# A change to a kernel

A Trainium2 kernel in raw Bass. Each change is traced through the code before it is run; then its result is given, and at the end why.

## The inputs

From the reference program:

~~~python
D_MODEL = 1024
BATCH = 1
SEQ = 512
DEPTH = 2
DEC_BATCH = 1
DEC_SEQ = 32
PAST_LEN = 256
CHUNK = 64
Q_BLOCK = 128
HEAD_DIM = 64
N_DIFF_HEADS = D_MODEL // 256
N_SB_HEADS = D_MODEL // 128
N_FOX_HEADS = D_MODEL // HEAD_DIM
DIFF_W = N_DIFF_HEADS * 2 * HEAD_DIM
SB_W = N_SB_HEADS * HEAD_DIM
FOX_W = N_FOX_HEADS * HEAD_DIM
ROPE_DIM = HEAD_DIM // 4
ROPE_THETA = 500000.0
N_EXPERTS = 16
N_GROUPS = 4
EXPERTS_PER_GROUP = N_EXPERTS // N_GROUPS
TOP_K = 2
D_EXPERT = D_MODEL // 2
N_EVEN = (DEPTH + 1) // 2
N_ODD = DEPTH // 2
FORGET_BIAS_INIT = 3.0
EPS = 1e-6
kernel_name = 'hybrid_stream_diff_sb_fox_moe_step'
_drawn_inputs = setup_inputs
def setup_inputs(seed: int = 0) -> dict:
    key = jax.random.key(seed)
    ks = iter(jax.random.split(key, 40))
    def nrm(shape, scale=1.0):
        return jax.random.normal(next(ks), shape, jnp.float32) * scale
    D = D_MODEL
    return {
        'x_prompt': nrm((BATCH, SEQ, D)),
        'x_sample': nrm((DEC_BATCH, DEC_SEQ, D)),
        'c_prompt': nrm((BATCH, D)),
        'c_sample': nrm((DEC_BATCH, D)),
        'cache_diff_k': nrm((N_EVEN, DEC_BATCH, PAST_LEN, N_DIFF_HEADS, 2 * HEAD_DIM)),
        'cache_diff_v': nrm((N_EVEN, DEC_BATCH, PAST_LEN, N_DIFF_HEADS, 2 * HEAD_DIM)),
        'cache_sb_k': nrm((N_EVEN, DEC_BATCH, PAST_LEN, N_SB_HEADS, HEAD_DIM)),
        'cache_sb_v': nrm((N_EVEN, DEC_BATCH, PAST_LEN, N_SB_HEADS, HEAD_DIM)),
        'cache_fox_k': nrm((N_ODD, DEC_BATCH, PAST_LEN, N_FOX_HEADS, HEAD_DIM)),
        'cache_fox_v': nrm((N_ODD, DEC_BATCH, PAST_LEN, N_FOX_HEADS, HEAD_DIM)),
        'cache_fox_logf': jax.nn.log_sigmoid(FORGET_BIAS_INIT + nrm((N_ODD, DEC_BATCH, PAST_LEN, N_FOX_HEADS))),
        'w_ada': nrm((DEPTH, D, 6 * D), 0.5 * D ** -0.5),
        'b_ada': nrm((DEPTH, 6 * D), 0.02),
        'norm_mix': 1.0 + nrm((DEPTH, D), 0.02),
        'norm_ffn': 1.0 + nrm((DEPTH, D), 0.02),
        'w_in_even': nrm((N_EVEN, D, 3 * DIFF_W + 3 * SB_W), D ** -0.5),
        'w_out_even': nrm((N_EVEN, DIFF_W + SB_W, D), (DIFF_W + SB_W) ** -0.5),
        'diff_lq1': nrm((N_EVEN, HEAD_DIM), 0.1),
        'diff_lk1': nrm((N_EVEN, HEAD_DIM), 0.1),
        'diff_lq2': nrm((N_EVEN, HEAD_DIM), 0.1),
        'diff_lk2': nrm((N_EVEN, HEAD_DIM), 0.1),
        'diff_subln': 1.0 + nrm((N_EVEN, 2 * HEAD_DIM), 0.02),
        'w_in_odd': nrm((N_ODD, D, 3 * FOX_W + N_FOX_HEADS), D ** -0.5),
        'b_forget': FORGET_BIAS_INIT + nrm((N_ODD, N_FOX_HEADS), 0.1),
        'w_out_odd': nrm((N_ODD, FOX_W, D), FOX_W ** -0.5),
        'w_router': nrm((D, N_EXPERTS), D ** -0.5),
        'b_router': nrm((N_EXPERTS,), 0.01),
        'w_gate': nrm((DEPTH, N_EXPERTS, D, D_EXPERT), D ** -0.5),
        'w_up': nrm((DEPTH, N_EXPERTS, D, D_EXPERT), D ** -0.5),
        'w_down': nrm((DEPTH, N_EXPERTS, D_EXPERT, D), D_EXPERT ** -0.5),
        'norm_final': 1.0 + nrm((D,), 0.02),
    }
def setup_inputs(seed=0):
    import zlib
    import numpy as np
    out = dict(_drawn_inputs(seed))
    spreads = {}
    factors = {}
    for name, (base, spread) in spreads.items():
        noise = np.random.default_rng([zlib.crc32(name.encode()), seed]).standard_normal(out[name].shape)
        drawn = base * np.exp(spread * noise) if base else spread * noise
        out[name] = __import__('jax').numpy.asarray(drawn.astype(out[name].dtype))
    for name, factor in factors.items():
        out[name] = (out[name] * factor).astype(out[name].dtype)
    return out
~~~

## The kernel

This version passes the check below. Parts that the changes do not touch are left out, as marked.

~~~python
from contextlib import ExitStack
import numpy as np
import concourse.bass as bass
from concourse import mybir
F32 = mybir.dt.float32
F32R = mybir.dt.float32r
BF16 = mybir.dt.bfloat16
I32 = mybir.dt.int32
ALU = mybir.AluOpType
ACT = mybir.ActivationFunctionType
X = mybir.AxisListType.X
P = 128
D = 1024
KD = D // P
SEQ, DEC, PAST = 512, 32, 256
NT = SEQ // P
TILES = NT + 1
TOK = SEQ + DEC
HD = 64
N_DIFF, N_SB, N_FOX = D // 256, D // 128, D // HD
QKV = 3 * D
CB = 512
NE, NG, EPG = 16, 4, 4
DE = D // 2
KE = DE // P
# ... lines 26 to 30 left out
HT_LEN = KD * TOK + P - DEC
def rows(t):
    return P if t < NT else DEC
def group(t):
    return 0 if t < NT else 1
# ... lines 36 to 48 left out
def encoder_step(nc, a, out, rope_dram):
    ctx = ExitStack()
    with ctx:
# ... lines 52 to 61 left out
        def r32(ap):
            return bass.AP(tensor=rounded[ap.tensor.name], offset=ap.offset, ap=ap.ap)
# ... lines 64 to 69 left out
        hT_flat = sb_both("hT", [P, HT_LEN])
        arena = sb_both("arena", [P, TILES * QKV])
        ring = sb_both("ring", [P, 3, KD * CB])
        bc_at = -(-nc.sbuf_base // 32) * 32
        bc = sb("bc", [P, 4, 2, D])
# ... lines 75 to 78 left out
        G1, A2, B2, G2 = range(4)
# ... lines 80 to 117 left out
        bank = [ctx.enter_context(nc.psum_tensor(f"bank{i}", [P, 512], F32)) for i in range(8)]
        hT = hT_flat[:, 0:KD * TOK].rearrange("p (k c) -> p k c", k=KD)
        hT2_flat = work[:, 0:HT_LEN]
# ... lines 121 to 200 left out
        def rest_sync(sp):
# ... lines 202 to 211 left out
            sp.dma_start(rope[0:DEC, NT, :, :].rearrange("p a b -> p (a b)"),
                         rope_dram[SEQ:TOK, :]).then_inc(g["load_rope"], 16)
            sp.dma_start(logf[:, 4:6, :], a["cache_fox_logf"][0, 0].rearrange("(t p) h -> p t h", p=P)).then_inc(g["load_rope"], 16)
        AD = sems("ada", "w0", "w1", "bias", "mv", "row", "spread", "shift", "stored", "mix", "ffn", "out")
# ... lines 216 to 224 left out
        def ada_bias(sp, l, c, b):
            sp.wait_ge(AD["stored"], 16 * c)
            sp.dma_start(ada_row[:, :], a["b_ada"][l, bass.ds(b * CB, CB)].partition_broadcast(2)).then_inc(AD["bias"], 16)
        def ada_store_before(sp, l, c, b):
            sp.wait_ge(AD["row"], c)
            sp.dma_start(mod_rows[l, :, bass.ds((b - 1) * CB, CB)], ada_row[:, :]).then_inc(AD["stored"], 16)
# ... lines 231 to 255 left out
        def ada_sync(sp):
            for c in range(4):
# ... lines 258 to 264 left out
                if c == 2:
                    sp.dma_start(pre_row, a["b_ada"][0, 0:4 * CB].partition_broadcast(2)).then_inc(AD["bias"], 64)
# ... lines 267 to 275 left out
        def norm_load(sp, l):
            sp.dma_start(normg, a["norm_mix"][l, :].partition_broadcast(P)).then_inc(AD["mix"], 16)
# ... lines 278 to 283 left out
        def ada_pe(pe):
            pe.sem_inc(AD["w0"], 48)
            pe.sem_inc(AD["w1"], 48)
# ... lines 287 to 310 left out
        def ada_act(act):
# ... lines 312 to 315 left out
            for c in range(2):
                for grp in range(2):
                    n = (P, DEC)[grp]
                    act.wait_ge(AD["spread"], 2 * c + grp + 1)
                    act.activation(mod1[0:n, 0, grp, CB * c:CB * c + CB], spread_bank(c, grp)[0:n, :], ACT.Copy).then_inc(AD["shift"], 1)
            act.wait_ge(g["load_rest"], 64)
            act.activation(r32(wf[:, 0, :]), wf[:, 1, :], ACT.Copy).then_inc(g["const"], 1)
            phase_end("act", act)
        def ada_dve(dve):
            def gain(c):
                for grp in range(2):
                    n = (P, DEC)[grp]
                    dve.wait_ge(AD["spread"], 2 * c + grp + 1)
                    cc = slice(CB * (c - 2), CB * (c - 1))
# ... lines 330 to 333 left out
            for c in range(4):
                dve.wait_ge(AD["mv"], 2 * c + 2)
                dve.wait_ge(AD["bias"], 64)
                ada_rows(dve, pre_row[:, CB * c:CB * c + CB], bank[c]).then_inc(AD["row"], 1)
            dve.wait_ge(AD["mix"], 16)
# ... lines 339 to 353 left out
        TILE_ORDER = (NT, 0, 1, 2, 3)
# ... lines 355 to 367 left out
        def row_gains(dve, l):
            s, o = NORM, 2 * l
            dve.wait_ge(AD["mix"], 16 + 80 * l)
            for grp in range(2):
                scale = scale_shift(f"norm_mix{l}", NT * grp)[0]
                dve.scalar_tensor_tensor(out=scale, in0=scale, scalar=1.0, in1=normg[0:(P, DEC)[grp], :],
                                         op0=ALU.add, op1=ALU.mult).then_inc(s["gain"], 1)
            dve.wait_ge(s["gain"], 2 * o + 2)
        def row_scale(dve, l, j):
# ... lines 377 to 379 left out
            dve.scalar_tensor_tensor(out=h_rows[0:r, t, :], in0=x[0:r, t, :], scalar=rstd[0:r, t:t + 1],
                                     in1=scale_shift(f"norm_mix{l}", t)[0], op0=ALU.mult, op1=ALU.mult).then_inc(s["scaled"], 1)
# ... lines 382 to 391 left out
        def row_high(act, l, j):
            s, o = NORM, 2 * l
            for half in range(2):
                act.wait_ge(s["tr"], 10 * o + 2 * j + half + 1)
                act.activation(r32(row_part(hT, j, half)), row_turned(j, half), ACT.Copy).then_inc(s["ev_a"], 1)
# ... lines 397 to 458 left out
        def split_product(acc, rows_hi, rows_lo, w_hi, w_lo, first, last):
            nc.tensor.matmul(acc, rows_hi, w_hi, start=first, stop=False)
            nc.tensor.matmul(acc, rows_hi, w_lo, start=False, stop=False)
            return nc.tensor.matmul(acc, rows_lo, w_hi, start=False, stop=last)
        def tile_cols(flat, k, t):
            c = TOK * k + P * t
            return r32(flat[:, c:c + P])
        NB, BW = 8, 3 * P
# ... lines 467 to 469 left out
        FU = sems("fu", "raw0", "raw1", "hi", "lo", "mm", "smp", "ev_a", "ev_v", "ev_s")
# ... lines 471 to 477 left out
        mix_flat = arena[:, 10624:10624 + HT_LEN]
        mixT = mix_flat[:, 0:KD * TOK].rearrange("p (k c) -> p k c", k=KD)
        def fuse_load(sp, l, b):
            g_b = NB * l + b
            if b >= 1:
                sp.wait_ge(FU["lo"], 4 * g_b)
                sp.wait_ge(FU["smp"], g_b)
            if l == 1:
                w = a["w_in_odd"][0][:, 0:QKV].rearrange("(k p) (s c) -> p k s c", p=P, s=3)
                c0 = P * b
            else:
                w = a["w_in_even"][0][:, 3 * CB * (b // N_DIFF):3 * CB * (b // N_DIFF + 1)].rearrange("(k p) (s c) -> p k s c", p=P, s=3)
                c0 = P * (b % N_DIFF)
            for h in range(2):
                dst = fu_raw[:, 4 * BW * h:4 * BW * (h + 1)].rearrange("p (k s c) -> p k s c", k=4, s=3)
                for k in range(4):
                    sp.dma_start(dst[:, k, :, :], w[:, 4 * h + k, :, c0:c0 + P]).then_inc(FU[f"raw{h}"], 16)
        def fuse_high(act, l, b, q):
            g_b = NB * l + b
            act.wait_ge(FU[f"raw{q // 2}"], 64 * g_b + 64)
            if b >= 2:
                act.wait_ge(FU["mm"], NT * (g_b - 1))
            c = slice(2 * BW * q, 2 * BW * (q + 1))
            act.activation(r32(fu_hi[b % 2][:, c]), fu_raw[:, c], ACT.Copy).then_inc(FU["hi"], 1)
        def fuse_low(dve, l, b, q):
            dve.wait_ge(FU["hi"], 4 * (NB * l + b) + q + 1)
            c = slice(2 * BW * q, 2 * BW * (q + 1))
            dve.tensor_tensor(r32(fu_lo[b % 2][:, c]), fu_raw[:, c], f32(fu_hi[b % 2][:, c]), ALU.subtract).then_inc(FU["lo"], 1)
        def fuse_product(pe, l, n, k0, k1):
# ... lines 507 to 514 left out
            hi, lo = r32(by_row(fu_hi[b % 2])), r32(by_row(fu_lo[b % 2]))
            for k in range(k0, k1):
                if t == 0 and k % 2 == 0:
                    pe.wait_ge(FU["lo"], 4 * (NB * l + b) + k // 2 + 1)
                last = split_product(bank[n % 2][:, 0:BW], tile_cols(hT_flat, k, t), tile_cols(hT2_flat, k, t),
                                     hi[:, k, :], lo[:, k, :], k == 0, k == KD - 1)
            if k1 == KD:
                last.then_inc(FU["mm"], 1)
# ... lines 523 to 532 left out
        def fuse_rows_out(eng, l, n):
# ... lines 534 to 536 left out
            elif t % 2 == 0:
# ... lines 538 to 551 left out
        def fuse_rows_free(eng, l, b):
# ... lines 553 to 556 left out
            elif b - 2 < N_DIFF:
# ... lines 558 to 561 left out
        def fuse_rows_act(act, l, n):
            b, t = n // TILES, n % TILES
            if n < NB * TILES and t in (0, 2):
                act.wait_ge(FU["mm"], NT * (NB * l + b) + t + 1)
                fuse_rows_free(act, l, b)
                act.activation(fu_rows[b % 2][:, t, :], bank[n % 2][:, 0:BW], ACT.Copy).then_inc(FU["ev_a"], 1)
        def fuse_rows_dve(dve, l, n):
            b, t = n // TILES, n % TILES
            if n < NB * TILES and t in (1, 3):
                dve.wait_ge(FU["mm"], NT * (NB * l + b) + t + 1)
                fuse_rows_free(dve, l, b)
# ... lines 573 to 578 stand in the diff
            c = 0
            for src, r in tiles:
                last = nc.tensor.transpose(out_bank[0:np_, c:c + r], src, ident[0:r, 0:r])
                c += r
# ... lines 583 to 587 left out
        F0 = sems("f0", "past0", "past1", "lam", "rope_self", "roped", "tr", "tr_ev", "o_ev")
        DF = sems("df", "s", "m", "e", "self_v", "w", "pt", "pt_ev", "pv", "sq", "ss", "self_a", "rs", "normed")
        SB = sems("sb", "z", "self_a", "e", "sp", "r", "tri", "w", "pv")
        f0_qT = arena[:, 3840:3840 + TOK]
# ... lines 592 to 605 left out
        def even_sync(sp):
# ... lines 607 to 611 left out
            def chunk_rest(c):
                if 4 < c <= 12:
                    ada_store_before(sp, 0, c, c)
                elif c > 12:
# ... lines 616 to 618 left out
                elif c < 16:
# ... lines 620 to 635 left out
        def even_pool(pool):
            heads = lambda n: a["cache_" + n][0, 0].rearrange("(t p) h d -> p t (h d)", p=P)
            def past(i):
                n, c0 = ("diff" if i < N_DIFF else "sb"), P * (i % N_DIFF)
                if i >= 2:
                    pool.wait_ge(F0["tr"], 3 * (i - 2) + 3)
# ... lines 642 to 645 left out
                pool.dma_start(f0_pk[i % 2], heads(n + "_k")[:, :, c0:c0 + P]).then_inc(F0[f"past{i % 2}"], 16)
                pool.dma_start(f0_pv[i % 2], heads(n + "_v")[:, :, c0:c0 + P]).then_inc(F0[f"past{i % 2}"], 16)
            def store(b):
                prompt_rows_out(pool, b)
                sample_rows_out(pool, b)
                if b < N_DIFF:
                    pool.wait_ge(F0["roped"], 2 * b + 2)
# ... lines 653 to 655 left out
                for n, c0 in zip(names, (P, 2 * P)):
                    pool.dma_start(out[n + "_p"][0, 0, :, d, :].rearrange("(t p) h d -> p t (h d)", p=P),
                                 fu_rows[b % 2][:, 0:NT, c0:c0 + P]).then_inc(out_sems[f"kv0_{b % 2}"], 16)
                    pool.dma_start(out[n + "_s"][0, 0, :, d, :].rearrange("p h d -> p (h d)"),
                                 fu_rows[b % 2][0:DEC, NT, c0:c0 + P]).then_inc(out_sems[f"kv0_{b % 2}"], 16)
# ... lines 661 to 684 left out
        def even_pe(pe):
# ... lines 686 to 690 left out
            def turn_q_k(i):
                if i >= 1:
                    unit_free(TILES * i - 2)
                if i < N_DIFF:
                    pe.wait_ge(F0["roped"], 2 * i + 1)
                else:
                    prompt_rows_out(pe, i)
                for n in range(2):
                    transpose_to(fx_bank(TILES * i, n), [(fu_rows[i % 2][:, t, P * n:P * n + P], P) for t in range(NT)],
                                 P).then_inc(F0["tr"], 1)
            def turn_rest(i):
                if i < N_DIFF:
                    pe.wait_ge(F0["roped"], 2 * i + 2)
                else:
                    sample_rows_out(pe, i)
                pe.wait_ge(F0[f"past{i % 2}"], 32 * (i // 2) + 32)
# ... lines 707 to 709 left out
                transpose_to(bank[7], [(f0_pk[i % 2][:, 0, :], P), (f0_pk[i % 2][:, 1, :], P), (new[0:DEC, NT, P:2 * P], DEC),
                                       (new[0:DEC, NT, 0:P], DEC)], P).then_inc(F0["tr"], 1)
            def first(u):
                i, t = u // TILES, u % TILES
                if t == 0:
                    pe.wait_ge(F0["tr_ev"], 3 * i + 3)
# ... lines 716 to 744 left out
            def out_free(u):
                i, t = u // TILES, u % TILES
                if t == 0 and i >= 1:
                    pe.wait_ge(F0["o_ev"], 2 * i)
                elif t == NT:
                    pe.wait_ge(F0["o_ev"], 2 * i + 1)
            def diff_values(u):
                i, t = u // TILES, u % TILES
                r, c0 = rows(t), P * (t % NT)
# ... lines 754 to 806 left out
            def sb_values(u):
# ... lines 808 to 812 left out
                if t < NT:
                    for h in range(2):
                        half, v0 = slice(HD * h, HD * h + HD), 2 * P + HD * h
                        last = nc.tensor.matmul(bank[6][half, P * j:SEQ], new[:, j, v0:v0 + HD], f0_pt[h][:, 0:SEQ - P * j],
                                                start=t == 0, stop=t == NT - 1, skip_group_check=True)
                else:
                    for n in range(3):
                        for h in range(2):
                            half, v0 = slice(HD * h, HD * h + HD), HD * h
# ... lines 822 to 835 left out
            def norm_sum(m):
                pe.wait_ge(DF["sq"], m + 1)
                if m < N_DIFF:
                    pe.wait_ge(F0["tr_ev"], 3 * (m + N_DIFF) + 3)
# ... lines 840 to 849 left out
            for u in range(UNITS):
                i, t = u // TILES, u % TILES
                n = u + TILES + 1
                if t == NT:
                    if i + 1 < NB:
                        turn_q_k(i + 1)
                    second(u)
# ... lines 857 to 864 stand in the diff
                else:
                    first(u + 1)
                    k = 4 if t == 0 else 2
# ... lines 868 to 870 left out
                        fuse_product(pe, 0, n, 0, k)
                    second(u)
                    if t == NT - 1:
# ... lines 874 to 879 stand in the diff
                    elif t == 0:
                        norm_sum(i - N_DIFF)
                    elif t == 1 and i == NB - 1:
                        norm_sum(N_DIFF)
                    elif t == 2:
# ... lines 885 to 892 left out
        def even_act(act):
# ... lines 894 to 958 left out
            def q_out(i):
                act.wait_ge(F0["tr"], 3 * i + 1)
                if i >= 1:
                    scores_done(i)
                act.activation(f0_qT[:, 0:SEQ], fx_bank(TILES * i, 0)[:, :], ACT.Copy, scale=HD ** -0.5).then_inc(F0["tr_ev"], 1)
            def late_out(i):
                act.wait_ge(F0["tr"], 3 * i + 3)
                act.activation(f0_kT[:, SEQ:SEQ + PAST + DEC], bank[7][:, 0:PAST + DEC], ACT.Copy)
                act.activation(f0_qT[:, SEQ:TOK], bank[7][:, PAST + DEC:PAST + 2 * DEC], ACT.Copy,
                               scale=HD ** -0.5).then_inc(F0["tr_ev"], 1)
            def norm_square(m):
                if m < N_DIFF:
                    act.wait_ge(F0["o_ev"], 2 * m + 1)
                    if m >= 1:
                        act.wait_ge(DF["normed"], m)
                    act.activation(df_sq, mixT[:, m, 0:SEQ], ACT.Square).then_inc(DF["sq"], 1)
                else:
                    act.wait_ge(F0["o_ev"], 2 * N_DIFF)
                    act.activation(df_sq_s.rearrange("p (h c) -> p h c", c=DEC), mixT[:, 0:N_DIFF, SEQ:TOK], ACT.Square).then_inc(DF["sq"], 1)
# ... lines 978 to 983 left out
            act.activation(lam[:, 0:2], lam[:, 0:2], ACT.Exp).then_inc(F0["lam"], 1)
# ... lines 985 to 1000 left out
            for u in range(UNITS):
# ... lines 1002 to 1007 left out
                if t < NT:
# ... lines 1009 to 1014 left out
                    elif t == 0 and i == NB - 1:
                        norm_square(N_DIFF)
                    elif t == 1:
# ... lines 1018 to 1026 stand in the diff
                    second(u)
                    if i + 1 < NB:
                        late_out(i + 1)
                    if N_DIFF - 1 <= i < NB - 1:
                        norm_square(i + 1 - N_DIFF)
            phase_end("act", act)
        def even_dve(dve):
# ... lines 1034 to 1040 left out
            def diff_weights(u):
# ... lines 1042 to 1046 left out
                dve.tensor_scalar(small[0:r, o + 5:o + 6], small[0:r, o + 5:o + 6], lam[0:r, 2:3], None, ALU.mult)
                lk.do(dve.tensor_scalar(p[0:r, 0, 0:n], p[0:r, 0, 0:n], small[0:r, o + 4:o + 5], None, ALU.mult))
                dve.scalar_tensor_tensor(out=p[0:r, 0, 0:n], in0=p[0:r, 1, 0:n], scalar=small[0:r, o + 5:o + 6],
                                         in1=p[0:r, 0, 0:n], op0=ALU.mult, op1=ALU.add).then_inc(DF["w"], 1)
# ... lines 1051 to 1063 left out
            def rope_rows(b, t0, nt, r):
# ... lines 1065 to 1070 left out
                rl.step(dve.tensor_tensor(t1, x1, cos, ALU.mult))
                rl.step(dve.tensor_tensor(t2, x2, sin, ALU.mult))
                rl.step(dve.tensor_tensor(t3, x2, cos, ALU.mult))
                rl.do(dve.tensor_tensor(t4, x1, sin, ALU.mult))
                dve.tensor_tensor(x1, t1, t2, ALU.subtract)
                dve.tensor_tensor(x2, t3, t4, ALU.add).then_inc(F0["roped"], 1)
                dve.wait_ge(F0["roped"], 2 * b + 1 + (t0 == NT))
# ... lines 1078 to 1083 left out
            def k_out(i):
                dve.wait_ge(F0["tr"], 3 * i + 2)
# ... lines 1086 to 1090 left out
                dve.tensor_copy(f0_kT[:, 0:SEQ], fx_bank(TILES * i, 1)[:, :]).then_inc(F0["tr_ev"], 1)
            def mixed(i, late):
# ... lines 1093 to 1097 left out
                if late:
                    dve.tensor_copy(mixT[:, i, SEQ:TOK], bank[6][:, 0:DEC]).then_inc(F0["o_ev"], 1)
                else:
                    dve.tensor_copy(mixT[:, i, 0:SEQ], bank[6][:, :]).then_inc(F0["o_ev"], 1)
            def norm_apply(m):
# ... lines 1103 to 1105 left out
                else:
                    o, z = mixT[:, 0:N_DIFF, SEQ:TOK], df_sq_s.rearrange("p (h c) -> p h c", c=DEC)
                dve.scalar_tensor_tensor(out=o, in0=o, scalar=subg[:, :], in1=z, op0=ALU.mult, op1=ALU.mult).then_inc(DF["normed"], 1)
            lk = Link(dve, DF["self_v"])
            rl = Link(dve, F0["rope_self"])
# ... lines 1111 to 1115 left out
            dve.wait_ge(F0["lam"], 1)
# ... lines 1117 to 1136 left out
            for u in range(UNITS):
# ... lines 1138 to 1143 left out
                if t < NT:
# ... lines 1145 to 1151 left out
                        ada_add(dve, ada_chunk(i, 0), bank[7])
                    second(u + 1)
                    if t == 2 and i >= N_DIFF:
# ... lines 1155 to 1163 stand in the diff
                    ada_add(dve, ada_chunk(i, 1), bank[7])
                    mixed(i, False)
                    if i + 1 < NB:
# ... lines 1167 to 1175 left out
        FX = sems("fx", "past0", "past1", "tr", "tr_ev", "s", "m", "e", "p", "pt", "pt_ev", "pv", "o_ev", "self_v")
        fx_qT = [arena[:, 3840 + 1344 * i:3840 + 1344 * i + TOK] for i in range(2)]
        fx_kT = [arena[:, 3840 + 1344 * i + TOK:3840 + 1344 * (i + 1)] for i in range(2)]
# ... lines 1179 to 1182 left out
        fg_y = arena[0:N_FOX, 7552:7552 + TOK]
        fg_e = arena[0:N_FOX, 8096:8096 + TOK]
        fg_logf = arena[0:N_FOX, 8640:8640 + TOK]
# ... lines 1186 to 1188 left out
        def fox_sync(sp):
# ... lines 1190 to 1197 left out
            def store(b):
                prompt_rows_out(sp, NB + b)
                sample_rows_out(sp, NB + b)
                for n, c0 in (("fox_k", P), ("fox_v", 2 * P)):
                    d = slice(2 * b, 2 * b + 2)
                    sp.dma_start(out[n + "_p"][0, 0, :, d, :].rearrange("(t p) h d -> p t (h d)", p=P),
                                 fu_rows[b % 2][:, 0:NT, c0:c0 + P]).then_inc(out_sems[f"kv1_{b % 2}"], 16)
                    sp.dma_start(out[n + "_s"][0, 0, :, d, :].rearrange("p h d -> p (h d)"),
                                 fu_rows[b % 2][0:DEC, NT, c0:c0 + P]).then_inc(out_sems[f"kv1_{b % 2}"], 16)
# ... lines 1207 to 1234 left out
        def fox_pe(pe):
# ... lines 1236 to 1293 left out
            def values(u):
# ... lines 1295 to 1297 left out
                if t == 0 and i >= 1:
                    pe.wait_ge(FX["o_ev"], 2 * i)
                elif t == NT:
                    pe.wait_ge(FX["o_ev"], 2 * i + 1)
                c0 = P * (t % NT)
                tiles = key_tiles(t)
                for n, (j, kr, c) in enumerate(tiles):
                    for h in range(2):
                        half, v0 = slice(HD * h, HD * h + HD), HD * h
                        if j < NT:
                            v = fu_rows[i % 2][:, j, 2 * P + v0:2 * P + v0 + HD]
                        elif j < 6:
# ... lines 1310 to 1312 left out
                        last = nc.tensor.matmul(bank[6][half, c0:c0 + r], v, fx_pt[h][0:kr, r * n:r * n + r],
# ... lines 1314 to 1326 left out
            for u in range(UNITS):
                i, t = u // TILES, u % TILES
                n = u + TILES + 1
                if t == NT:
                    if i + 1 < NB:
                        turn_q_k(i + 1)
                    turn(u)
# ... lines 1334 to 1341 stand in the diff
                else:
                    scores(u + 1)
                    k = 4 if t == 0 else 2
# ... lines 1345 to 1347 left out
                        fuse_product(pe, 1, n, 0, k)
                    turn(u)
                    if t == NT - 1:
# ... lines 1351 to 1356 stand in the diff
                    if t < NT - 1:
                        fuse_product(pe, 1, n, 6, KD)
            phase_end("pe", pe)
        def fox_act(act):
# ... lines 1361 to 1388 left out
            def late_out(i):
                act.wait_ge(FX["tr"], 3 * i + 3)
                act.activation(fx_kT[i % 2][:, SEQ:SEQ + PAST + DEC], bank[7][:, 0:PAST + DEC], ACT.Copy)
                act.activation(fx_qT[i % 2][:, SEQ:TOK], bank[7][:, PAST + DEC:PAST + 2 * DEC], ACT.Copy,
# ... lines 1393 to 1426 left out
            for u in range(UNITS):
# ... lines 1428 to 1432 left out
                    probs(u)
                if t < NT:
                    if i + 2 < NB:
# ... lines 1436 to 1444 stand in the diff
                    turned(u)
                    if i + 1 < NB:
                        late_out(i + 1)
            phase_end("act", act)
        def fox_dve(dve):
# ... lines 1450 to 1456 left out
            def normed(u):
# ... lines 1458 to 1463 left out
                for h in range(2):
                    dve.tensor_scalar(fx_p[u % 2][h][0:r, 0:n], fx_p[u % 2][h][0:r, 0:n], small[0:r, c + h:c + h + 1], None,
                                      ALU.mult).then_inc(FX["p"], 1)
# ... lines 1467 to 1471 left out
            def mixed(i, late):
                dve.wait_ge(FX["pv"], TILES * i + (TILES if late else NT))
                if late:
                    dve.tensor_copy(mixT[:, i, SEQ:TOK], bank[6][:, 0:DEC]).then_inc(FX["o_ev"], 1)
                else:
                    dve.tensor_copy(mixT[:, i, 0:SEQ], bank[6][:, :]).then_inc(FX["o_ev"], 1)
# ... lines 1478 to 1505 left out
            lk.do(dve.tensor_scalar(fg_y[:, SEQ:TOK], bank[6][0:N_FOX, 0:DEC], bf_t[:, :], None, ALU.add))
# ... lines 1507 to 1514 left out
            lk.do(dve.tensor_copy(fg_late[:, PAST:PAST + DEC], fg_logf[:, SEQ:TOK]))
            dve.tensor_tensor_scan(fg_cum[:, 0:SEQ], ones[0:N_FOX, 0:1].to_broadcast([N_FOX, SEQ]), fg_logf[:, 0:SEQ], 0.0,
                                   ALU.mult, ALU.subtract)
            lk.do(dve.tensor_tensor_scan(fg_cum[:, SEQ:SEQ + PAST + DEC], ones[0:N_FOX, 0:1].to_broadcast([N_FOX, PAST + DEC]),
                                         fg_late, 0.0, ALU.mult, ALU.subtract))
# ... lines 1520 to 1528 left out
            for u in range(UNITS):
                i, t = u // TILES, u % TILES
                fuse_rows_dve(dve, 1, u + TILES)
                if t == 0:
                    if i >= 1:
                        mixed(i - 1, True)
                    normed(u)
                if t < NT:
                    maxima(u + 1)
                    if i + 2 < NB:
                        fuse_low(dve, 1, i + 2, t)
# ... lines 1540 to 1548 stand in the diff
                        k_out(i + 1)
                        maxima(u + 1)
            mixed(NB - 1, True)
            phase_end("dve", dve)
# ... lines 1553 to 1598 stand in the diff
                if j in OUT_POOL:
                    pe.wait_ge(s["shifted"], 3 * o + j + 1)
                else:
                    pe.wait_ge(s["shift_v"], 2 * o + j - 2)
                if j >= 1:
                    pe.wait_ge(s["ev_a"], EV_A[o] + j)
                    pe.wait_ge(s["ev_v"], EV_V[o] + j)
                for half in range(2):
                    for k in range(4):
# ... lines 1608 to 1620 stand in the diff
            router_logits(pe, name, TILES - 1).then_inc(RT["logits"], 1)
            phase_end("pe", pe)
        def out_act(act, l):
# ... lines 1624 to 1632 stand in the diff
                act.activation(hT[:, 0:4, cols(OUT_TILES[j])], turned(j, 0), ACT.Copy).then_inc(s["ev_a"], 1)
            for j, t in enumerate(OUT_TILES):
                r = rows(t)
                z = rstd[0:r, t:t + 1]
                act.wait_ge(OUT["add"], 5 * l + j + 1)
# ... lines 1638 to 1645 left out
            phase_end("act", act)
        def turned(j, half):
            return bank[4 + half][:, :].rearrange("p (k c) -> p k c", k=4)[:, :, 0:rows(OUT_TILES[j])]
# ... lines 1649 to 1655 stand in the diff
            for grp in range(2):
                scale = scale_shift(name, NT * grp)[0]
                dve.scalar_tensor_tensor(out=scale, in0=scale, scalar=1.0, in1=normg[0:(P, DEC)[grp], :],
                                         op0=ALU.add, op1=ALU.mult).then_inc(s["gain"], 1)
            dve.wait_ge(AD["out"], 32 * (l + 1))
            dve.wait_ge(s["gain"], 2 * o + 2)
            def evacuate(j):
                dve.wait_ge(s["tr"], 10 * o + 2 * j + 2)
                dve.tensor_copy(hT[:, 4:8, cols(OUT_TILES[j])], turned(j, 1)).then_inc(s["ev_v"], 1)
            for j, t in enumerate(OUT_TILES):
# ... lines 1666 to 1673 stand in the diff
                    evacuate(j - 1)
                dve.wait_ge(s["rstd"], TILES * o + j + 1)
                dve.scalar_tensor_tensor(out=h_rows[0:r, t, :], in0=x[0:r, t, :], scalar=rstd[0:r, t:t + 1],
                                         in1=scale_shift(name, t)[0], op0=ALU.mult, op1=ALU.mult).then_inc(s["scaled"], 1)
# ... lines 1678 to 1682 left out
        def out_pool(pool, l):
            s, o = NORM, 2 * l + 1
            for j in OUT_POOL:
                t = OUT_TILES[j]
# ... lines 1687 to 1690 left out
        MO = sems("mo", "wg0", "wg1", "wu0", "wu1", "wd0", "wd1", "wl0", "wl1", "hi_g", "hi_u", "hi_d", "lo_g", "lo_u", "lo_d",
                  "lop_g", "lop_u", "lop_d", "x", "tx", "xh", "xl", "g", "sg", "u", "a", "at", "ah", "al", "d", "ev", "y", "now_tok", "now_out")
# ... lines 1693 to 1700 left out
        SLAB = KD * CB
        m_low = {"g": ring[:, 0, :], "u": ring[:, 1, :], "d": ring[:, 2, :]}
        m_high = {"g": hT_flat[:, 0:SLAB], "u": work[:, 0:SLAB], "d": arena[:, 10240:10240 + SLAB]}
        def slab_of(c, last_down):
            return "g" if last_down else c
        def piece(v, q):
# ... lines 1707 to 1714 left out
        def split_high(act, c, n, *pieces, last_down=None):
            v = slab_of(c, last_down is not None)
            for q in pieces:
# ... lines 1718 to 1722 left out
                act.activation(r32(piece(m_high[v], q)), piece(m_low[v], q), ACT.Copy).then_inc(MO[f"hi_{c}"], 1)
        def split_low(dve, c, n, *pieces, last_down=False):
# ... lines 1725 to 1764 left out
        def route_act(act, l):
# ... lines 1766 to 1769 left out
            act.activation(e_rows[:, SEQ:TOK], bank[7][0:NE, 0:DEC], ACT.Exp, scale=-1.0).then_inc(s["e"], 1)
# ... lines 1771 to 1794 left out
        def item_rows_in(pool, n, i):
# ... lines 1796 to 1798 left out
            pool.indirect_dma_start(m_x, None, moe_in, bass.IndirectOffsetOnAxis(now_tok[:, :], 0),
                                    bounds_check=TOK - 1, oob_is_err=False).then_inc(MO["x"], 16)
        def item_rows_out(pool, n, i):
# ... lines 1802 to 1804 left out
            pool.indirect_dma_start(moe_out, bass.IndirectOffsetOnAxis(now_out[:, :], 0), m_y, None,
                                    bounds_check=2 * TOK - 1, oob_is_err=False).then_inc(MO["y"], 16)
        def route_dve(dve, l):
# ... lines 1808 to 1810 left out
            sig, sel, pair, selm, tmp, oh1, oh2, dst = rv(1), rv(2), rv(3, 120), rv(5), rv(6), rv(7), rv(8), rv(13)
# ... lines 1812 to 1911 left out
        def moe_sync(sp, l):
# ... lines 1913 to 1920 left out
            sp.wait_ge(OUT["mm"], 10 * (l + 1))
# ... lines 1922 to 1927 left out
            sp.dma_start(moe_in[SEQ:TOK, :], h_rows[0:DEC, NT, :]).then_inc(RT["h"], 16)
# ... lines 1929 to 1954 left out
            else:
                sp.dma_start(nf, a["norm_final"].partition_broadcast(P)).then_inc(AD["mix"], 16)
# ... lines 1957 to 1959 left out
            for c in range(2):
                sp.dma_start(c_y[NT][c][0:DEC, :], moe_out[TOK * c + SEQ:TOK * (c + 1), :]).then_inc(CO[f"y{NT}"], 16)
# ... lines 1962 to 1964 left out
        def moe_pe(pe, l):
# ... lines 1966 to 1980 left out
            def gate_or_up(c, n):
# ... lines 1982 to 1988 left out
                hi, lo = (r32(v[c].rearrange("p (k c) -> p k c", k=KD)) for v in (m_high, m_low))
# ... lines 1990 to 2002 left out
            def down_before(n, last_down=False):
                pe.wait_ge(s["al"], n)
                hi, lo = (r32(v[slab_of("d", last_down)].rearrange("p (k c) -> p k c", k=KE)) for v in (m_high, m_low))
# ... lines 2006 to 2029 left out
        def moe_act(act, l):
# ... lines 2031 to 2046 left out
            def act_high_before(n):
                act.wait_ge(s["at"], n)
                act.activation(r32(m_ah), bank[6][:, :].rearrange("p (k c) -> p k c", k=KE), ACT.Copy).then_inc(s["ah"], 1)
            def results_before(n, stored):
# ... lines 2051 to 2054 left out
                for h in range(2):
                    act.activation(m_y[:, CB * h:CB * h + CB], bank[4 + h][:, :], ACT.Copy,
                                   scale=slot_gate[:, bass.ds(i, 1)]).then_inc(s["ev"], 1)
# ... lines 2058 to 2086 left out
        def moe_dve(dve, l):
# ... lines 2088 to 2099 left out
            def product(n):
                dve.wait_ge(s["u"], n + 1)
                dve.wait_ge(s["sg"], n + 1)
                dve.wait_ge(s["at"], n)
                dve.tensor_tensor(m_a, bank[3][:, :], m_sg, ALU.mult).then_inc(s["a"], 1)
# ... lines 2105 to 2130 left out
        def moe_pool(pool, l):
# ... lines 2132 to 2143 left out
            def rows_out_before(n):
                pool.wait_ge(MO["ev"], 2 * n)
# ... lines 2146 to 2187 left out
        def final_dve(dve):
            dve.wait_ge(AD["mix"], 96 + 16)
            combine(dve, 1, 0)
            for j, t in enumerate(TILE_ORDER):
# ... lines 2192 to 2195 left out
                dve.scalar_tensor_tensor(out=h_rows[0:r, t, :], in0=x[0:r, t, :], scalar=rstd[0:r, t:t + 1],
                                         in1=nf[0:r, :], op0=ALU.mult, op1=ALU.mult).then_inc(NORM["scaled"], 1)
# ... lines 2198 to 2308 left out
~~~

## The check

Each version is built for the chip and then run in the instruction-level simulator with its race detector on. The run must end, and the outputs must be finite and agree with the reference within bounds. A version can fail by a data race, a semaphore race, a deadlock, NaN or inf, wrong values, a read of memory that it has not written, or a refusal by the build. The simulator fills memory that was never written with NaN and refuses most reads of bytes that still belong to an earlier tile.

## Change 1, to the kernel above

~~~diff
--- before.py
+++ after.py
@@ -573,6 +573,7 @@
                 dve.tensor_copy(fu_rows[b % 2][:, t, :], bank[n % 2][:, 0:BW]).then_inc(FU["ev_v"], 1)
         def sample_bank(b):
             return bank[6] if b == 0 else bank[(TILES * b - 1) % 2]
+        OUT_STEP = (((), (0, 1), (2, 3, 4), (5, 6)), ((), (0, 1), (2, 3, 4), (5, 6)))
         def fx_bank(u, h):
             return bank[2 + 2 * (u % 2) + h]
         def transpose_to(out_bank, tiles, np_):
@@ -857,8 +858,12 @@
                     fuse_product(pe, 0, n, 4, 5)
                     if i + 1 < NB:
                         turn_rest(i + 1)
+                    else:
+                        out_product(pe, 0, 0, 0, OUT_KS[0][2:6])
                     fuse_product(pe, 0, n, 5, 7)
                     values(u)
+                    if i == NB - 1:
+                        out_product(pe, 0, 1, 0, OUT_KS[0][0:6])
                     if i + 1 < NB:
                         first(u + 1)
                     fuse_product(pe, 0, n, 7, KD)
@@ -874,6 +879,8 @@
                         fuse_product(pe, 0, n + 1, 0, 4)
                     else:
                         fuse_product(pe, 0, n, k, 6)
+                    if i == NB - 1 and t == NT - 1:
+                        out_product(pe, 0, 0, 0, OUT_KS[0][0:2])
                     values(u)
                     if t == 0 and i < N_DIFF:
                         ada_matvec(pe, ada_chunk(i, 0), bank[7])
@@ -1018,9 +1025,9 @@
                         norm_scale(i - N_DIFF)
                     elif t == 2 and i == NB - 1:
                         norm_scale(N_DIFF)
-                    if i == NB - 1 and t >= 2:
-                        out_high(act, 0, 2 * t - 4)
-                        out_high(act, 0, 2 * t - 3)
+                    if i == NB - 1:
+                        for n in OUT_STEP[0][t]:
+                            out_high(act, 0, n)
                 else:
                     if i + 1 < NB:
                         q_out(i + 1)
@@ -1155,9 +1162,9 @@
                         norm_apply(i - N_DIFF)
                     elif t == 3 and i == NB - 1:
                         norm_apply(N_DIFF)
-                    if i == NB - 1 and t >= 2:
-                        out_low(dve, 0, 2 * t - 4)
-                        out_low(dve, 0, 2 * t - 3)
+                    if i == NB - 1:
+                        for n in OUT_STEP[0][t]:
+                            out_low(dve, 0, n)
                 else:
                     if i + 1 < N_DIFF:
                         rope_sample(i + 1)
@@ -1334,8 +1341,12 @@
                     fuse_product(pe, 1, n, 4, 5)
                     if i + 1 < NB:
                         turn_rest(i + 1)
+                    else:
+                        out_product(pe, 1, 0, 0, OUT_KS[1][4:6])
                     fuse_product(pe, 1, n, 5, 7)
                     values(u)
+                    if i == NB - 1:
+                        out_product(pe, 1, 1, 0, OUT_KS[1][0:6])
                     if i + 1 < NB:
                         scores(u + 1)
                     fuse_product(pe, 1, n, 7, KD)
@@ -1351,6 +1362,8 @@
                         fuse_product(pe, 1, n + 1, 0, 4)
                     else:
                         fuse_product(pe, 1, n, k, 6)
+                    if i == NB - 1 and t == NT - 1:
+                        out_product(pe, 1, 0, 0, OUT_KS[1][0:4])
                     values(u)
                     if t == 1:
                         ada_matvec(pe, i + 16, bank[7])
@@ -1436,9 +1449,9 @@
                         fuse_high(act, 1, i + 2, t)
                     probs(u + 1)
                     turned(u)
-                    if i == NB - 1 and t >= 2:
-                        out_high(act, 1, 2 * t - 4)
-                        out_high(act, 1, 2 * t - 3)
+                    if i == NB - 1:
+                        for n in OUT_STEP[1][t]:
+                            out_high(act, 1, n)
                 else:
                     if i + 1 < NB:
                         q_out(i + 1)
@@ -1540,9 +1553,9 @@
                     if t == 3:
                         ada_add(dve, i + 16, bank[7])
                     normed(u + 1)
-                    if i == NB - 1 and t >= 2:
-                        out_low(dve, 1, 2 * t - 4)
-                        out_low(dve, 1, 2 * t - 3)
+                    if i == NB - 1:
+                        for n in OUT_STEP[1][t]:
+                            out_low(dve, 1, n)
                 else:
                     mixed(i, False)
                     if i + 1 < NB:
@@ -1553,46 +1566,59 @@
         OUT = sems("outp", "w0", "w1", "hi", "lo", "mm", "ev", "add")
         out_hi = [ring[:, 2, :], arena[:, 5120:5120 + KD * CB]]
         o_tmp = [arena[:, 10240 + D * i:10240 + D * (i + 1)] for i in range(2)]
-        OUT_TILES = TILE_ORDER
+        OUT_TILES = (0, NT, 1, 2, 3)
         OUT_POOL = (0, 1, 2)
-        def out_quarter(i):
-            q = i % 4
-            if 4 <= i < 8:
-                c0, c1 = 2 * TOK * q + (P - DEC if q else 0), min(2 * TOK * (q + 1) + P - DEC, KD * TOK)
-                return hT2_flat[:, c0:c1], hT_flat[:, c0:c1], mix_flat[:, c0:c1]
-            n, c = (0 if i < 4 else 1), slice(2 * CB * q, 2 * CB * (q + 1))
-            return out_hi[n][:, c], ring[:, 1 - n, c], ring[:, 1 - n, c]
+        W0, MIX, W1 = ([(c, q) for q in range(4)] for c in ("w0", "mix", "w1"))
+        OUT_PIECES = (W0 + [MIX[2], MIX[0], MIX[1], MIX[3]] + W1, W0 + MIX + W1)
+        def out_piece(piece):
+            c, q = piece
+            if c == "mix":
+                cc = slice(2 * TOK * q, 2 * TOK * (q + 1))
+                return hT2_flat[:, cc], hT_flat[:, cc], mix_flat[:, cc]
+            n, cc = (0 if c == "w0" else 1), slice(2 * CB * q, 2 * CB * (q + 1))
+            return out_hi[n][:, cc], ring[:, 1 - n, cc], ring[:, 1 - n, cc]
+        def out_split(l, *pieces):
+            return 12 * l + max(OUT_PIECES[l].index(v) for v in pieces) + 1
         def out_load_block(sp, l, n):
             sp.wait_ge(FU["mm"], NT * NB * (l + 1))
             sp.dma_start(ring[:, 1 - n, :].rearrange("p (k c) -> p k c", k=KD),
                          a["w_out_even" if l == 0 else "w_out_odd"][0][:, CB * n:CB * n + CB].rearrange("(k p) c -> p k c", p=P)
                          ).then_inc(OUT[f"w{n}"], 16)
         def out_high(act, l, i):
-            hi, low, whole = out_quarter(i)
-            if not 4 <= i < 8:
-                act.wait_ge(OUT[f"w{i // 8}"], 16 * l + 16)
+            c, q = OUT_PIECES[l][i]
+            hi, low, whole = out_piece((c, q))
+            if c != "mix":
+                act.wait_ge(OUT[c], 16 * l + 16)
+            elif q < 3:
+                act.wait_ge((F0, FX)[l]["o_ev"], 2 * (NB - 2))
+                if l == 0 and q < 2:
+                    act.wait_ge(DF["normed"], N_DIFF + 1)
             act.activation(r32(hi), whole, ACT.Copy).then_inc(OUT["hi"], 1)
         def out_low(dve, l, i):
-            hi, low, whole = out_quarter(i)
+            hi, low, whole = out_piece(OUT_PIECES[l][i])
             dve.wait_ge(OUT["hi"], 12 * l + i + 1)
             dve.tensor_tensor(r32(low), whole, f32(hi), ALU.subtract).then_inc(OUT["lo"], 1)
+        def out_product(pe, l, j, n, ks):
+            t = OUT_TILES[j]
+            hi, lo = (r32(v.rearrange("p (k c) -> p k c", k=KD)) for v in (out_hi[n], ring[:, 1 - n, :]))
+            if j >= 2:
+                pe.wait_ge(OUT["ev"], 10 * l + 2 * (j - 2) + n + 1)
+            for k in ks:
+                if j == 0:
+                    pe.wait_ge(OUT["lo"], out_split(l, (f"w{n}", k // 2), ("mix", k // 2)))
+                elif j == 1:
+                    pe.wait_ge(OUT["lo"], out_split(l, (f"w{n}", k // 2), *(MIX if k >= 6 else MIX[0:3])))
+                last = split_product(bank[2 * n + j % 2][:, :], tile_cols(hT2_flat, k, t), tile_cols(hT_flat, k, t),
+                                     hi[:, k, :], lo[:, k, :], k == OUT_KS[l][0], k == KD - 1)
+            if ks[-1] == KD - 1:
+                last.then_inc(OUT["mm"], 1)
+        OUT_KS = ((4, 5, 0, 1, 2, 3, 6, 7), (0, 1, 2, 3, 4, 5, 6, 7))
         def kv_stored(eng, l):
             for n in range(2):
                 eng.wait_ge(out_sems[f"kv{l}_{n}"], 16 * 2 * NB)
         def out_pe(pe, l):
             s, o = NORM, 2 * l + 1
             name = f"norm_ffn{l}"
-            def product(j, n):
-                t = OUT_TILES[j]
-                hi, lo = (r32(v.rearrange("p (k c) -> p k c", k=KD)) for v in (out_hi[n], ring[:, 1 - n, :]))
-                if j >= 2:
-                    pe.wait_ge(OUT["ev"], 10 * l + 2 * (j - 2) + n + 1)
-                for k in range(KD):
-                    if j == 0 and k % 2 == 0:
-                        pe.wait_ge(OUT["lo"], 12 * l + (4, 8)[n] + k // 2 + 1)
-                    last = split_product(bank[2 * (j % 2) + n][:, :], tile_cols(hT2_flat, k, t), tile_cols(hT_flat, k, t),
-                                         hi[:, k, :], lo[:, k, :], k == 0, k == KD - 1)
-                last.then_inc(OUT["mm"], 1)
             def turn(j):
                 t = OUT_TILES[j]
                 r = rows(t)
@@ -1608,13 +1634,14 @@
                         d0 = P * (4 * half + k)
                         last = nc.tensor.transpose(bank[4 + half][:, P * k:P * k + r], h_rows[0:r, t, d0:d0 + P], ident[0:r, 0:r])
                     last.then_inc(s["tr"], 1)
-            product(0, 0)
-            product(0, 1)
+            for j in range(2):
+                out_product(pe, l, j, 0, OUT_KS[l][6:])
+            out_product(pe, l, 0, 1, OUT_KS[l])
             for j in range(1, TILES):
-                product(j, 0)
                 if j >= 2:
+                    out_product(pe, l, j, 0, OUT_KS[l])
                     router_logits(pe, name, j - 2)
-                product(j, 1)
+                out_product(pe, l, j, 1, OUT_KS[l])
                 turn(j - 1)
             router_logits(pe, name, TILES - 2)
             turn(TILES - 1)
@@ -1624,9 +1651,7 @@
             s, o = NORM, 2 * l + 1
             act.preload_act_table_set("natural_log_exp_and_others")
             act.activation(r32(hT2_flat[:, KD * TOK:HT_LEN]), ones[:, 0:P - DEC], ACT.Copy)
-            for i in range(4, 8):
-                out_high(act, l, i)
-            for i in range(8, 12):
+            for i in range(7, 12):
                 out_high(act, l, i)
             def evacuate(j):
                 act.wait_ge(s["tr"], 10 * o + 2 * j + 1)
@@ -1649,7 +1674,7 @@
         def out_dve(dve, l):
             s, o = NORM, 2 * l + 1
             name = f"norm_ffn{l}"
-            for i in range(4, 12):
+            for i in range(7, 12):
                 out_low(dve, l, i)
             kv_stored(dve, l)
             dve.wait_ge(AD["ffn"], 112 * (l + 1))
@@ -1666,8 +1691,8 @@
                 r, tmp = rows(t), o_tmp[j % 2]
                 for n in range(2):
                     c = slice(CB * n, CB * n + CB)
-                    dve.wait_ge(OUT["mm"], 10 * l + 2 * j + n + 1)
-                    dve.tensor_tensor(tmp[0:r, c], bank[2 * (j % 2) + n][0:r, :], bc[0:r, G1, group(t), c], ALU.mult).then_inc(OUT["ev"], 1)
+                    dve.wait_ge(OUT["mm"], 10 * l + (2 * n + j if j < 2 else 2 * j + n) + 1)
+                    dve.tensor_tensor(tmp[0:r, c], bank[2 * n + j % 2][0:r, :], bc[0:r, G1, group(t), c], ALU.mult).then_inc(OUT["ev"], 1)
                 dve.wait_ge(OUT["ev"], 10 * l + 2 * j + 2)
                 dve.tensor_tensor(x[0:r, t, :], x[0:r, t, :], tmp[0:r, :], ALU.add).then_inc(OUT["add"], 1)
                 if j >= 1:
~~~

### Trace

1. The hunks in order:
 - `OUT_STEP` sets which pieces `out_high`/`out_low` take per step t of the last head pair.
 - `even_pe`: `out_product` calls at u=38 and u=39 (banks 0, 1).
 - `even_act`, `even_dve`: pieces 0..6 instead of 0..3.
 - `fox_pe`, `fox_act`, `fox_dve`: the same for l=1.
 - OUT section: tile order (0, NT, 1, 2, 3), `OUT_PIECES`, `out_piece` without the 96-column offset, new waits on `o_ev` and `DF["normed"]`, `out_product` moved out of `out_pe`, banks now `2*n + j%2`, `OUT_KS`.
 - `out_pe`: only the remaining products. `out_act`, `out_dve`: pieces 7..11.
 - `out_dve`: new `OUT["mm"]` thresholds and bank index.

2. Piece counts. `OUT_STEP` gives t=1: 0,1; t=2: 2,3,4; t=3: 5,6. The out phase takes 7..11. Twelve pieces per layer are issued in order on both engines, so `12*l + i + 1` stays exact. The two layers differ only in the order within `OUT_PIECES`, and `out_split` looks each index up.

3. Are the mix pieces complete when read? Piece q holds heads 2q and 2q+1. `mixed` increments `o_ev` twice per i, so heads 0..5 are complete at 12, and `2 * (NB - 2)` = 12. In layer 0 heads 0..3 are also normalised: `norm_apply` for m=0..3 plus the sample one gives 5, equal to `N_DIFF + 1`. Head 6 and 7 columns are in q=3, whose high is taken only in `out_act`, as before. The data is ready.

4. Are the destinations free? Highs go to `hT2_flat`, lows to `hT_flat`, the fuse operands. `out_load_block` waits for `NT * NB * (l + 1)` prompt products, and act waits on w0 before piece 0. The block 7 sample product falls at n=34, u=28. In layer 0 `turn_rest(7)` at u=34 waits `sample_rows_out`, and act's `late_out(7)` follows it, so pieces at u=37 come after. The layer 1 body of `turn_rest` is left out, but `late_out` waits on its `FX["tr"]`. W0 pieces 0 and 1 move to t=1 and their highs write `ring[:, 2, :]`. Two highs and two lows of 8*384=3072 make 12288, the size of the ring, which suggests the ring is the fuse slabs; the exact placement is left out. The w0 wait orders those slabs' readers.

5. Banks 0 and 1 for the early groups. The last fuse product uses n=38, and its evacuation precedes the u=34 transposes that wait on it. At u=38, n=44, so fusion has nothing left. Scores use `bank[2 + 2 * (u % 2) + h]`, banks 2..5; output is 6; turning and ada use 7. An open group in bank 0 across u=38, u=39 and `out_pe` meets no other `start` in that bank. The Trainium skill's PSUM page says a `first_mm` clears only its own bank and quadrants.

6. Slices of `OUT_KS`. Layer 0, j=0: (4,5), (0,1,2,3), (6,7). Layer 1, j=0: (0..3), (4,5), (6,7). For j=1: six, then two. Start is at the first k, stop at k=7, each k occurs once. n=1 and j>=2 use the full list. No product is missed or repeated.

7. Could the early waits deadlock? Layer 0, u=38: k=4 waits for max(2,4)+1=5, made by dve at step 37. At u=39, k=0..3 wait for 6 and 7, made at step 38. Piece 5's high waits for normed 5, which dve gives at step 38 before its `out_low(5)`; the norm chain comes from PE at t=1 and act at t=2. PE issues `first(39)` and `second(38)` before the product at 38, and `second(39)` before that at 39. The hidden stick-breaking helpers leave exact intermediate waits unseen, but no printed edge makes the cycle.
 Layer 1, u=38: k=2,3 wait for 12+6, piece 5 at step 38. Dve first needs `normed(39)`, hence `probs(39)`, hence PE `scores(39)`, which is issued earlier in the same PE step. Act needs `turned(38)`, after `turn(38)`, also earlier. Neither needs `values(38)` by a printed line. No cycle appears.

8. Sample tile overflow. `tile_cols` takes 128 columns from `TOK*k + 512`, so 96 belong to k+1. For j=1 and k<=4 the wait covers mix 0..2. For k=5 the range is 3232..3360, while mix 3 begins at 3264. Does an unwritten value enter? These columns hold the finite rounded rows of the earlier norm, and they affect only output rows 32 and up; dve reads `[0:r]` with r=32. So no NaN and no wrong used value.
 Is it a race with `out_high(7)` and `out_low(7)`, which write 3264 onward in the next phase? PE makes this read at u=39 after `values`, and then runs `phase_end("pe", pe)`. Act and dve reach piece 7 only after their own `phase_end`. Piece 7 has no wait for PE, nor for head 7's `o_ev`, so act is ordered behind dve by the phase boundary. Whether that boundary also joins PE is in left-out lines. The matching call on PE, act and dve points to a join of the three, under which the read is ordered; this remains the main exposure.

9. For k=6,7 in `out_pe`, j=1 waits for all `MIX`, 12*l+8. The tail columns for k=7 are written in `hT2_flat` by act before piece 7 in its FIFO. Mix 3 is covered too.

10. Evacuation. PE's mm order is (0,0)=1, (1,0)=2, (0,1)=3, (1,1)=4, (2,0)=5, (2,1)=6. Dve waits 1, 3, 2, 4 for (0,0), (0,1), (1,0), (1,1), then 5, 6. They match. Reuse of bank `2n + j%2` at j=2 waits ev 1 and 2, from the same bank's readers. A total of 10 per layer leaves the `moe_sync` wait right. `turn(0)` follows `out_product(1,1)` and uses banks 4 and 5, away from 0..3.

11. New tile order. `cols(OUT_TILES[j])`, `turned` and dve all index through it; pool takes j 0..2, whose second is now NT, with `rows` giving 32. The last router product alone increments `logits`, so its readers do not depend on position. The body of `router_logits` and the other `moe_sync` waits are left out.

12. Forecast. Counts, banks and completeness agree, and the deadlock questions close on PE issue order. The riskiest new access is PE's k=5 read of the sample tile at 3264..3360 before mix 3 exists; its result is discarded, and `phase_end("pe", pe)` is what separates it from piece 7. A pass is expected, with a data race there as the main alternative.

Verdict before the run: it passes the check (chance of passing: 70 in 100).

### Result

The version passed the check. It also gave the right result on a Trainium2 chip.

## Why change 1 passed

A near version failed with a data race:

~~~text
PsumBankConflict: PSUM bank conflict (core 0): DVE READ(bank2) and the earlier PE WRITE(bank2) both use PSUM bank 2, partitions 0-31, and nothing orders them: the earlier instruction is PE instruction #2170 and engine DVE is only synchronized with PE instructions through #2149.
Prior Instruction I-3462 :  PE Matmult out=[dt.float32@bank2_set:[[512, 128], [1, 512]]] in=[dt.float32r@arena_r_50_set+8192:[[15360, 128], [1, 512]], dt.float32r@hT_r_49_set+3264:[[4448, 128], [1, 128]]] start_tensor_calc=False stop_tensor_calc=False tile_size=(128, 128) tile_position=(0, 0) 
[cut]
~~~

From that version to this one (the hunks that bear on the fault; 6 others are left out):

~~~diff
--- before.py
+++ after.py
@@ -1694,5 +1692,5 @@
                 for n in range(2):
                     c = slice(CB * n, CB * n + CB)
-                    dve.wait_ge(OUT["mm"], 10 * l + 2 * j + n + 1)
+                    dve.wait_ge(OUT["mm"], 10 * l + (2 * n + j if j < 2 else 2 * j + n) + 1)
                     dve.tensor_tensor(tmp[0:r, c], bank[2 * n + j % 2][0:r, :], bc[0:r, G1, group(t), c], ALU.mult).then_inc(OUT["ev"], 1)
                 dve.wait_ge(OUT["ev"], 10 * l + 2 * j + 2)
~~~

PE completes products as (0,0), (1,0), (0,1), (1,1), because the loop over `OUT_KS[l][6:]` closes both n=0 groups before `out_product(pe, l, 0, 1, OUT_KS[l])` starts. DVE evacuates (0,0), (0,1), (1,0), (1,1), so its thresholds must follow PE's order. The line `10 * l + (2 * n + j if j < 2 else 2 * j + n) + 1` does this: waits 1, 3, 2, 4, then 5 and 6 for j=2. `bank[2 * n + j % 2]` matches on both engines.

The near version waited for `10 * l + 2 * j + n + 1`, so (0,1) waited for 2. That value was reached when (1,0) in bank 1 finished, while (0,1) was still accumulating in bank 2. The message names that pair: DVE read of bank2 against a PE matmul with `hT_r` at 3264 = 544*6 and `arena_r` at 8192 = 5120+512*6, which is j=0, n=1, k=6, with start and stop both False. It is PE #2170, 21 instructions past #2149, and seven k of three matmuls are 21.

The rule comes from the message (nothing orders the two uses of a bank). The Trainium skill's PSUM page states that such a collision on the chip is a hardware error.

The trace in hindsight. The forecast was right. Step 10 decided it: it recounted PE's completion order against DVE's waits and matched the banks. Step 8 rested on left-out lines: the body of `phase_end`, and the calls to it at the ends of `even_pe` and `even_dve`. The passing run shows no reported race between PE's k=5 read of 3232..3360 and piece 7, which begins at 3264; it does not show which hidden line orders them. Step 4's placement of the fuse slabs in the ring was a guess, as were the hidden helpers in step 7 and the unseen bodies in step 11; the run reported no race or deadlock there.

To carry over. When a change reorders the products that increment one counting semaphore, number the increments in the producer's new order and check each consumer threshold against the bank it then reads.
